# A change to a kernel

A Trainium2 kernel in Tile for eight cores. Each change is traced through the code before it is run; then its result is given, and at the end why.

## The inputs

From the reference program:

~~~python
D_MODEL = 1024
BATCH = 1
SEQ = 512
DEPTH = 1
N_META = 16
EPS = 1e-6
ATT_HEADS = 8
ATT_HEAD_DIM = 64
ATT_WIDTH = ATT_HEADS * ATT_HEAD_DIM
Q_BLOCK = 128
HGRN_HEADS = 8
HGRN_K = 128
HGRN_V = 128
HGRN_KEY_WIDTH = HGRN_HEADS * HGRN_K
HGRN_WIDTH = HGRN_HEADS * HGRN_V
HGRN_CHUNK = 64
N_GROUPS = 4
EXPERTS_PER_GROUP = 8
N_EXPERTS = N_GROUPS * EXPERTS_PER_GROUP
TOP_K = 2
EXPERT_FF = 512
MOE_BLOCK = 128
IN_SIZES = (ATT_WIDTH, ATT_WIDTH, ATT_WIDTH, ATT_HEADS, HGRN_KEY_WIDTH, HGRN_KEY_WIDTH, HGRN_WIDTH, HGRN_WIDTH, D_MODEL, D_MODEL)
IN_WIDTH = sum(IN_SIZES)
kernel_name = 'hybrid_fox_hgrn2_hier_moe_block'
_drawn_inputs = setup_float32
def setup_float32(seed: int = 0) -> dict:
    key = jax.random.key(0)
    ks = jax.random.split(key, 18)
    n = jax.random.normal
    f32 = jnp.float32
    return {
        'x': n(ks[0], (BATCH, SEQ, D_MODEL), f32),
        'meta_tokens': n(ks[1], (N_META, D_MODEL), f32),
        'norm_mix_w': 1.0 + 0.02 * n(ks[2], (DEPTH, D_MODEL), f32),
        'w_in': n(ks[3], (DEPTH, D_MODEL, IN_WIDTH), f32) * D_MODEL ** -0.5,
        'attn_forget_b': 3.0 + 0.5 * n(ks[4], (DEPTH, ATT_HEADS), f32),
        'hgrn_lb_logits': 0.1 * n(ks[5], (DEPTH + 1, HGRN_KEY_WIDTH), f32),
        'hgrn_norm_w': 1.0 + 0.02 * n(ks[6], (DEPTH, HGRN_V), f32),
        'w_attn_out': n(ks[7], (DEPTH, ATT_WIDTH, D_MODEL), f32) * ATT_WIDTH ** -0.5,
        'w_hgrn_out': n(ks[8], (DEPTH, HGRN_WIDTH, D_MODEL), f32) * HGRN_WIDTH ** -0.5,
        'w_o': n(ks[9], (DEPTH, D_MODEL, D_MODEL), f32) * D_MODEL ** -0.5,
        'norm_ffn_w': 1.0 + 0.02 * n(ks[10], (DEPTH, D_MODEL), f32),
        'w_router_group': n(ks[11], (DEPTH, D_MODEL, N_GROUPS), f32) * D_MODEL ** -0.5,
        'b_router_group': 0.01 * n(ks[12], (DEPTH, N_GROUPS), f32),
        'w_router_expert': n(ks[13], (DEPTH, D_MODEL, N_EXPERTS), f32) * D_MODEL ** -0.5,
        'b_router_expert': 0.01 * n(ks[14], (DEPTH, N_EXPERTS), f32),
        'w_expert_in': n(ks[15], (DEPTH, N_EXPERTS, D_MODEL, 2 * EXPERT_FF), f32) * D_MODEL ** -0.5,
        'w_expert_out': n(ks[16], (DEPTH, N_EXPERTS, EXPERT_FF, D_MODEL), f32) * EXPERT_FF ** -0.5,
        'norm_final_w': 1.0 + 0.02 * n(ks[17], (D_MODEL,), f32),
    }
def setup_float32(seed=0):
    import zlib
    import numpy as np
    out = dict(_drawn_inputs(seed))
    spreads = {}
    factors = {'norm_mix_w': 2.969,
     'hgrn_norm_w': 16.431,
     'b_router_group': 26.597,
     'b_router_expert': 27.175,
     'norm_final_w': 8.239,
     'norm_ffn_w': 5.762}
    for name, (base, spread) in spreads.items():
        noise = np.random.default_rng([zlib.crc32(name.encode()), seed]).standard_normal(out[name].shape)
        drawn = base * np.exp(spread * noise) if base else spread * noise
        out[name] = jnp.asarray(drawn.astype(out[name].dtype))
    for name, factor in factors.items():
        out[name] = (out[name] * factor).astype(out[name].dtype)
    return out
def setup_inputs():
    return {k: jnp.asarray(v).astype(jnp.bfloat16) for k, v in setup_float32(0).items()}
~~~

## The kernel

This version passes the check below. Parts that the changes do not touch are left out, as marked.

~~~python
import contextlib
import concourse.bass as bass
import concourse.tile as tile
from concourse import mybir
F32 = mybir.dt.float32
BF = mybir.dt.bfloat16
FH = mybir.dt.float16
ALU = mybir.AluOpType
AF = mybir.ActivationFunctionType
AX = mybir.AxisListType
EPS = 1e-6
GROUPS = [list(range(8))]
R8 = ("core_a", "core_b", "hbm")
def input_shard_spec():
    return {
        "w_expert_in": (None, R8, None, None),
        "w_expert_out": (None, R8, None, None),
    }
def kernel(tc, ins, outs):
    nc = tc.nc
    V, S, P, T, Y = nc.vector, nc.scalar, nc.gpsimd, nc.tensor, nc.sync
    out = outs[0]
# ... lines 23 to 28 left out
    ):
        pools = [es.enter_context(tc.psum_pool(name="ps", bufs=2))]
        def bank(dt=F32, name="b", tag="t"):
            return pools[-1].tile([128, 512 if dt == F32 else 1024], dt, tag=tag, name=name)
        def st(shape, dt=F32, name=None):
            return sb.tile(shape, dt, name=name)
        K = 1024
        def ot(off, shape, dt, name):
            return ov.tile(shape, dt, name=name, offset=off)
        def tt(name):
            return tp.tile([128, 528], F32, tag="T", name=name)
        S.add_instruction(mybir.InstLoadActFuncSet(name=nc.get_next_instruction_name(), act_func_set_id=6, ins=[], outs=[]))
        pid = nc.partition_id()
        x = ins["x"]
        xt = ot(81 * K, [128, 4, 1024], BF, "xt")
        xm = ot(89 * K, [16, 1024], BF, "xm")
        rows = st([19, 128], BF, "rows")
        for hf in range(2):
            cs_ = slice(hf * 512, hf * 512 + 512)
            Y.dma_start(out=xt[:, :, cs_], in_=x[0, :, cs_].rearrange("(j p) c -> p j c", p=128))
        S.dma_start(out=rows[0:8, :], in_=ins["norm_mix_w"][0, :].rearrange("(a p) -> a p", a=8))
        S.dma_start(out=xm[:], in_=ins["meta_tokens"][:, :])
        S.dma_start(out=rows[8:16, :], in_=ins["norm_ffn_w"][0, :].rearrange("(a p) -> a p", a=8))
        S.dma_start(out=rows[16:17, :], in_=ins["hgrn_norm_w"][:, :])
        S.dma_start(out=rows[17:19, :], in_=ins["hgrn_lb_logits"][:, bass.ds(pid * 128, 128)])
        w_in = ins["w_in"]
        wi = ot(48 * K, [128, 8, 961], BF, "wi")
        def wload(dst, base, n):
            Y.dma_start(
                out=wi[:, :, dst : dst + n],
                in_=w_in[0, :, bass.ds(pid * n + base, n)].rearrange("(k p) c -> p k c", p=128),
            )
        wload(128, 2568, 128)
        wload(0, 0, 64)
        wload(64, 512, 64)
        wload(256, 1544, 128)
        wload(384, 1024, 64)
        wload(448, 3592, 128)
        wload(576, 1536, 1)
        wload(577, 4616, 128)
        wload(705, 5640, 128)
        wload(833, 6664, 128)
        bfb = st([128, 1], BF, "bfb")
        Y.dma_start(out=bfb[:], in_=ins["attn_forget_b"][0:1, bass.ds(pid, 1)].to_broadcast([128, 1]))
        bff = st([128, 1], F32, "bff")
        P.tensor_copy(out=bff[:], in_=bfb[:])
        xown = st([128, 512], BF, "xown")
        for hf in range(2):
            Y.dma_start(out=xown[hf * 64 : hf * 64 + 64, :], in_=x[0, bass.ds(pid * 64, 64), hf * 512 : hf * 512 + 512])
        wat = ot(0, [128, 8, 1024], BF, "wat")
        for hf in range(2):
            Y.dma_start(out=wat[hf * 64 : hf * 64 + 64, :, :], in_=ins["w_attn_out"][0].rearrange("(h p) c -> p h c", p=64))
        whg = ot(16 * K, [128, 8, 1024], BF, "whg")
        Y.dma_start(out=whg[:], in_=ins["w_hgrn_out"][0].rearrange("(h p) c -> p h c", p=128))
        wo = ot(32 * K, [128, 8, 1024], BF, "wo")
        Y.dma_start(out=wo[:], in_=ins["w_o"][0].rearrange("(h p) c -> p h c", p=128))
        wr = st([128, 8, 36], BF, "wr")
        Y.dma_start(out=wr[:, :, 0:4], in_=ins["w_router_group"][0].rearrange("(k p) c -> p k c", p=128))
        Y.dma_start(out=wr[:, :, 4:36], in_=ins["w_router_expert"][0].rearrange("(k p) c -> p k c", p=128))
        brt = st([128, 36], BF, "brt")
        Y.dma_start(out=brt[:, 0:4], in_=ins["b_router_group"][0:1, :].to_broadcast([128, 4]))
        Y.dma_start(out=brt[:, 4:36], in_=ins["b_router_expert"][0:1, :].to_broadcast([128, 32]))
        wfb = st([128, 512], BF, "wfb")
        wlb = st([128, 512], BF, "wlb")
        nf = ins["norm_final_w"].rearrange("(a c) -> a c", a=1)
        for hf in range(2):
            Y.dma_start(out=wfb[hf * 64 : hf * 64 + 64, :], in_=ins["norm_ffn_w"][0:1, hf * 512 : hf * 512 + 512].to_broadcast([64, 512]))
            Y.dma_start(out=wlb[hf * 64 : hf * 64 + 64, :], in_=nf[0:1, hf * 512 : hf * 512 + 512].to_broadcast([64, 512]))
        we1, we2 = [], []
        def wexp(e, t1, t2):
            Y.dma_start(out=t1[:], in_=ins["w_expert_in"][0, e].rearrange("(k p) c -> p k c", p=128))
            Y.dma_start(out=t2[:], in_=ins["w_expert_out"][0, e].rearrange("(k p) c -> p k c", p=128))
            we1.append(t1)
            we2.append(t2)
# ... lines 103 to 111 left out
        identf = st([128, 128], F32, "identf")
        P.affine_select(identf[:], zf[:], pattern=[[-1, 128]], compare_op=ALU.not_equal, fill=1.0, base=0, channel_multiplier=1)
        identb = st([128, 128], BF, "identb")
        P.tensor_copy(out=identb[:], in_=identf[:])
        identh = st([128, 128], FH, "identh")
        P.tensor_copy(out=identh[:], in_=identf[:])
        negm = st([128, 128], BF, "negm")
        P.affine_select(negm[:], zf[:], pattern=[[-1, 128]], compare_op=ALU.is_ge, fill=-1e30, base=0, channel_multiplier=1)
        of = st([128, 128], F32, "of")
        P.memset(of[:], 1.0)
        hmask = st([128, 64], F32, "hmask")
        for hf in range(2):
            sl = slice(hf * 64, hf * 64 + 64)
            P.affine_select(hmask[sl, :], of[sl, 0:64], pattern=[[1, 64]], compare_op=ALU.is_ge, fill=0.0, base=0, channel_multiplier=-1)
        smask = st([128, 528], BF, "smask")
        P.memset(smask[:], 1.0)
        P.memset(smask[:, 0:528:64], 0.0)
        o128 = st([128, 128], BF, "o128")
        P.memset(o128[:], 1.0 / 128)
        pair = st([128, 2, 64], F32, "pair")
        for hf in range(2):
            P.tensor_tensor(out=pair[:, hf], in0=identf[:, 0:64], in1=identf[:, 64:128], op=ALU.add)
        P.tensor_scalar(pair[:], pair[:], 1.0 / 1024, None, ALU.mult)
        tri = st([128, 2, 64], BF, "tri")
# ... lines 136 to 139 left out
        iot = st([128, 64], F32, "iot")
        P.iota(iot[:], pattern=[[1, 64]], base=0, channel_multiplier=0, allow_small_or_imprecise_dtypes=True)
        man = es.enter_context(tc.manual_schedule(engines={mybir.EngineType.PE, mybir.EngineType.Activation, mybir.EngineType.DVE}))
        def B(i, dt=F32, name="b"):
            return pools[-1].tile([128, 512 if dt == F32 else 1024], dt, tag=f"B{i}", name=name, bufs=1)
        cols = st([128, 19], F32, "cols")
        junk = ot(91 * K, [128, 1024], BF, "junk")
        ss = st([128, 5], F32, "ss")
        V.memset(ss[:], 1.0)
        cs = st([128, 3, 9], F32, "cs")
        V.memset(cs[:], 0.0)
# ... lines 151 to 154 left out
        V.memset(zfa[:], 0.0)
        wz = ot(100 * K, [128, 512], BF, "wz")
        V.memset(wz[:], 0.0)
        warm = B(7, F32, "warm")
        for i in range(6):
            T.matmul(warm[:], wz[:, 0:128], wz[:], start=True, stop=True)
        pc = B(0, BF, "pc")
        T.transpose(pc[:, 0:8], rows[0:8, :], identb[0:8, 0:8])
        V.tensor_copy(out=cols[:, 0:8], in_=pc[:, 0:8])
        hh = ot(64 * K, [128, 8, 528], BF, "hh")
        hl = ot(64 * K + 8448, [128, 8, 528], BF, "hl")
        fh, qk, qh = B(0, F32, "fh"), B(1, F32, "qk"), B(2, F32, "qh")
        HP = (hh, hl)
        def trans(k):
            pt = B(3 + k % 3, BF, "pt")
            ks = slice(k * 128, k * 128 + 128)
            for j in range(4):
                T.transpose(pt[:, j * 128 : j * 128 + 128], xt[:, j, ks], identb[:])
            T.transpose(pt[:, 512:528], xm[:, ks], identb[0:16, 0:16])
            S.activation(hh[:, k, :], pt[:, 0:528], AF.Copy, scale=cols[:, k : k + 1])
            V.scalar_tensor_tensor(hl[:, k, :], pt[:, 0:528], cols[:, k : k + 1], hh[:, k, :], ALU.mult, ALU.subtract)
        def square(j):
            if j < 4:
                S.activation(junk[:], xt[:, j, :], AF.Square, accum_out=ss[:, j : j + 1])
            else:
                S.activation(junk[0:16, :], xm[:], AF.Square, accum_out=ss[0:16, 4:5])
        rst = st([128, 5], F32, "rst")
        trans(0)
        trans(1)
        for k in range(8):
            if k < 6:
                trans(k + 2)
            for i in range(2):
                for b, c0 in ((fh, 128), (qk, 0), (qh, 256)):
                    T.matmul(b[:], wi[:, k, c0 : c0 + 128], HP[i][:, k, 0:512], start=(k == 0 and i == 0), stop=(k == 7 and i == 1), skip_group_check=True)
            if 1 <= k < 6:
                square(k - 1)
        S.activation(rst[:], ss[:], AF.Ln, scale=1.0 / 1024, bias=epsc[:])
        S.activation(rst[:], rst[:], AF.Exp, scale=-0.5)
        rbc = st([128, 528], F32, "rbc")
        dg = ot(93 * K, [128, 5, 128], F32, "dg")
        for j in range(5):
            V.tensor_scalar(dg[:, j], identf[:], rst[:, j : j + 1], None, ALU.mult)
        pr = B(6, F32, "pr")
        pmt = B(5, F32, "pmt")
        for j in range(4):
            T.matmul(pr[:, j * 128 : j * 128 + 128], of[:], dg[:, j], start=True, stop=True)
        S.copy(rbc[:, 0:512], pr[:])
        T.matmul(pmt[:, 32:48], of[:], dg[:, 4, 0:16], start=True, stop=True)
        for gi, c0 in ((0, 128), (1, 0)):
            for k in range(8):
                for i in range(2):
                    T.matmul(pmt[:, gi * 16 : gi * 16 + 16], wi[:, k, c0 : c0 + 128], HP[i][:, k, 512:528], start=(k == 0 and i == 0), stop=(k == 7 and i == 1))
        pc2 = B(3, BF, "pc2")
        T.transpose(pc2[:, 0:19], rows[:], identb[0:19, 0:19])
        S.copy(rbc[:, 512:528], pmt[:, 32:48])
        vv = st([128, 5, 64], FH, "vv")
        vi = st([128, 5, 128], F32, "vi")
        vbank = {4: 4, 0: 3, 1: 6, 2: 7, 3: 5}
        pvb = {}
        def pv(j):
            n = 128 if j < 4 else 16
            b = pvb[j] = B(vbank[j], F32, f"pv{j}")
            for k in range(8):
                for i, h in enumerate(HP):
                    T.matmul(b[0:n, 0:193], h[:, k, j * 128 : j * 128 + n], wi[:, k, 384:577], start=(k == 0 and i == 0), stop=(k == 7 and i == 1))
        def pv_ev(j):
            n = 128 if j < 4 else 16
            b = pvb[j]
            S.activation(vv[0:n, j], b[0:n, 0:64], AF.Copy, scale=rst[0:n, j : j + 1])
            S.activation(vi[0:n, j], b[0:n, 64:192], AF.Copy, scale=rst[0:n, j : j + 1])
            V.tensor_scalar(zfa[0:n, j : j + 1], b[0:n, 192:193], rst[0:n, j : j + 1], bff[0:n], ALU.mult, ALU.add)
        def proj(i, c0, name):
            b = B(i, F32, name)
            def part(k0, k1):
                for k in range(k0, k1):
                    for i, h in enumerate(HP):
                        T.matmul(b[:], wi[:, k, c0 : c0 + 128], h[:, k, 0:512], start=(k == 0 and i == 0), stop=(k == 7 and i == 1), skip_group_check=True)
            return b, part
        V.tensor_copy(out=cols[:, 8:19], in_=pc2[:, 8:19])
        hnw = st([128, 1], F32, "hnw")
        wrp = st([128, 8, 36], F32, "wrp")
        V.tensor_scalar(hnw[:], cols[:, 16:17], 0.5, None, ALU.mult)
        P.tensor_tensor(out=wrp[:], in0=wr[:], in1=cols[:, 8:16].unsqueeze(2).to_broadcast([128, 8, 36]), op=ALU.mult)
        zfh = tt("zfh")
        V.tensor_tensor(out=zfh[:, 0:512], in0=fh[:], in1=rbc[:, 0:512], op=ALU.mult)
        V.tensor_tensor(out=zfh[:, 512:528], in0=pmt[:, 0:16], in1=rbc[:, 512:528], op=ALU.mult)
        lbc = st([128, 3], F32, "lbc")
        dl = st([128, 1], F32, "dl")
        el = st([128, 2], F32, "el")
        V.tensor_tensor(out=dl[:], in0=cols[:, 18:19], in1=cols[:, 17:18], op=ALU.subtract)
        S.activation(el[:, 0:1], dl[:], AF.Exp)
        S.activation(el[:, 1:2], dl[:], AF.Exp, scale=-1.0)
        sg = tt("sg")
        S.activation(sg[:], zfh[:], AF.Exp, scale=-1.0)
        V.tensor_tensor(out=qa[0:64, :], in0=qk[0:64, :], in1=rbc[0:64, 0:512], op=ALU.mult)
        V.tensor_scalar(el[:], el[:], 1.0, None, ALU.add)
        V.reciprocal(lbc[:, 0:2], el[:])
        V.tensor_scalar(lbc[:, 2:3], lbc[:, 1:2], -1.0, None, ALU.mult)
        pv(4)
        pv(0)
        V.tensor_scalar(sg[:], sg[:], 1e18, 1.0, ALU.min, ALU.add)
        S.activation(sg[:], sg[:], AF.Ln)
        S.activation(sg[:], sg[:], AF.Exp, scale=-1.0)
        lf = tt("lf")
        S.activation(lf[:], sg[:], AF.Ln, scale=lbc[:, 1:2], bias=lbc[:, 0:1])
        V.tensor_tensor(out=ka[0:64, 0:512], in0=qk[64:128, :], in1=rbc[64:128, 0:512], op=ALU.mult)
        V.tensor_tensor(out=ka[0:64, 512:528], in0=pmt[64:128, 16:32], in1=rbc[64:128, 512:528], op=ALU.mult)
        pv_ev(4)
        pv(1)
        kh = tt("kh")
        V.tensor_scalar(kh[:], sg[:], lbc[:, 2:3], lbc[:, 1:2], ALU.mult, ALU.add)
        bb = tt("bb")
        V.tensor_tensor_scan(bb[:], smask[:], lf[:], 0.0, ALU.mult, ALU.add)
        pv_ev(0)
        pv(2)
        db = tt("db")
        bv = bb[:, 0:512].rearrange("p (n c) -> p n c", c=64)
        V.tensor_tensor(out=db[:, 0:512].rearrange("p (n c) -> p n c", c=64), in0=bv, in1=bv[:, :, 31:32].to_broadcast([128, 8, 64]), op=ALU.subtract)
        V.tensor_tensor(out=db[:, 512:528], in0=bb[:, 512:528], in1=bb[:, 519:520].to_broadcast([128, 16]), op=ALU.subtract)
        V.tensor_scalar(db[:], db[:], 80.0, -80.0, ALU.min, ALU.max)
        ki = tt("ki")
        S.activation(ki[:], db[:], AF.Exp, scale=-1.0)
        e1 = tt("e1")[:, 0:512]
        S.activation(e1[:], db[:, 0:512], AF.Exp)
        pv_ev(1)
        pv(3)
        V.tensor_copy(out=cs[:, 0, 0:8], in_=bv[:, :, 31])
        V.tensor_copy(out=cs[:, 0, 8:9], in_=bb[:, 519:520])
        V.tensor_copy(out=cs[:, 1, 0:8], in_=bv[:, :, 63])
        V.tensor_copy(out=cs[:, 1, 8:9], in_=bb[:, 527:528])
        V.tensor_tensor(out=cs[:, 1], in0=cs[:, 1], in1=cs[:, 0], op=ALU.subtract)
        V.tensor_tensor(out=ki[:], in0=ki[:], in1=kh[:], op=ALU.mult)
        V.tensor_tensor(out=cs[:, 2, 0:7], in0=cs[:, 1, 0:7], in1=cs[:, 0, 1:8], op=ALU.add)
        V.tensor_tensor(out=cs[:, 2, 8:9], in0=cs[:, 1, 8:9], in1=cs[:, 0, 0:1], op=ALU.add)
        S.activation(cs[:, 2, :], cs[:, 2, :], AF.Exp)
        pv_ev(2)
        V.scalar_tensor_tensor(e1[:], rbc[:, 0:512], 128.0 ** -0.5, e1[:], ALU.mult, ALU.mult)
        qi = tt("qi")[:, 0:512]
        V.tensor_tensor(out=qi[:], in0=qh[:], in1=e1[:], op=ALU.mult)
        kit = ot(85 * K, [128, 5, 128], F32, "kit")
        pk = B(3, F32, "pk")
        for j in range(4):
            T.transpose(pk[:, j * 128 : j * 128 + 128], ki[:, j * 128 : j * 128 + 128], identf[:])
        pkm = B(4, F32, "pkm")
        T.transpose(pkm[0:16, 0:128], ki[:, 512:528], identf[:])
        pv_ev(3)
        la = st([128, 5], F32, "la")
        ab = st([128, 5], F32, "ab")
        V.scalar_tensor_tensor(ab[:], zfa[:], -1.0, zfa[:], ALU.mult, ALU.max)
        S.activation(ab[:], ab[:], AF.Exp, scale=-1.0)
        S.activation(ab[:], ab[:], AF.Ln, bias=1.0)
        V.scalar_tensor_tensor(la[:], zfa[:], 0.0, ab[:], ALU.min, ALU.subtract)
        S.copy(kit[0:16, 4], pkm[0:16, 0:128])
        S.copy(kit[:, 0:4], pk[:].rearrange("p (j c) -> p j c", j=4))
        pg, g_part = proj(1, 577, "pg")
        g_part(0, 2)
        prow = B(6, F32, "prow")
        prw2 = B(5, F32, "prw2")
        T.matmul(prw2[0:1, 0:16], la[0:16, 4:5], identf[0:16, 0:16], start=True, stop=True)
        for j in range(4):
            T.matmul(prow[0:1, j * 128 : j * 128 + 128], la[:, j : j + 1], identf[:], start=True, stop=True)
        crow = st([1, 528], F32, "crow")
        V.tensor_tensor_scan(crow[:, 512:528], of[0:1, 0:16], prw2[0:1, 0:16], 0.0, ALU.mult, ALU.add)
        V.tensor_tensor_scan(crow[:, 0:512], of[0:1, 0:1].to_broadcast([1, 512]), prow[0:1, :], crow[:, 527:528], ALU.mult, ALU.add)
        st_sc = ot(92 * K, [128, 8, 128], F32, "st_sc")
        uu = ot(96 * K, [128, 7, 128], F32, "uu")
        pm = B(4, F32, "pm")
        T.matmul(pm[:, 0:128], kit[0:16, 4], vi[0:16, 4], start=True, stop=True)
        S.activation(st_sc[:, 0], pm[:, 0:128], AF.Copy, scale=cs[:, 2, 8:9])
        S.activation(ka[64:65, :], crow[:], AF.Copy, scale=-8.0)
        pkv = [B(7, F32, "pkv0"), B(0, F32, "pkv1")]
        for j in range(4):
            for hf in range(2):
                sl = slice(hf * 64, hf * 64 + 64)
                if j * 2 + hf < 7:
                    T.matmul(pkv[hf][:, j * 128 : j * 128 + 128], kit[sl, j], vi[sl, j], start=True, stop=True)
        sc = ot(100 * K, [128, 4, 2, 64], F32, "sc")
        P.memset(sc[:], 0.0)
        psc = B(5, F32, "psc")
        for n in range(8):
            hf = n % 2
            T.matmul(psc[hf * 64 : hf * 64 + 64, (n // 2) * 64 : (n // 2) * 64 + 64], ki[:, n * 64 : n * 64 + 64], qi[:, n * 64 : n * 64 + 64], start=True, stop=True)
        def state(n):
            pv_ = pkv[n % 2][:, (n // 2) * 128 : (n // 2) * 128 + 128]
            if n == 0:
                V.tensor_tensor(out=uu[:, 0], in0=st_sc[:, 0], in1=pv_, op=ALU.add)
            else:
                V.scalar_tensor_tensor(uu[:, n], uu[:, n - 1], cs[:, 2, n - 1 : n], pv_, ALU.mult, ALU.add)
            S.activation(st_sc[:, n + 1], uu[:, n], AF.Copy, scale=cs[:, 2, n : n + 1])
        def scmask():
            for hf in range(2):
                sl = slice(hf * 64, hf * 64 + 64)
                V.tensor_tensor(out=sc[sl, :, hf, :], in0=psc[sl, 0:256].rearrange("p (j c) -> p j c", j=4), in1=hmask[sl, :].unsqueeze(1).to_broadcast([64, 4, 64]), op=ALU.mult)
        send = st([128, 8, 3, 64], BF, "send")
        recv = st([128, 8, 3, 64], BF, "recv")
        sbank = (3, 6, 2, 4)
        pbank = (3, 6, 2, 4)
        obank = (5, 3, 6, 2)
        A = {}
        def a_scores(i):
            w = 128 * (i + 1)
            qs_ = qa[:, i * 128 : i * 128 + 128]
            b = B(sbank[i], F32, f"sco{i}")
            bm = b[:, w : w + 16] if i < 3 else B(7, F32, "scm")[:, 0:16]
            T.matmul(b[:, 0:w], qs_, ka[:, 0:w], start=True, stop=False)
            T.matmul(b[:, w - 128 : w], identb[:], negm[:], start=False, stop=True)
            T.matmul(bm, qs_, ka[:, 512:528], start=True, stop=True)
            A[i] = dict(b=b, bm=bm, w=w)
        def a_max(i):
            a = A[i]
            mx = a["mx"] = st([128, 1], F32, f"mx{i}")
            if i < 3:
                V.tensor_reduce(mx[:], a["b"][:, 0 : a["w"] + 16], AX.X, ALU.max)
                V.tensor_scalar(mx[:], mx[:], -0.125, None, ALU.mult)
            else:
                mm = st([128, 1], F32, "mm")
                V.tensor_reduce(mm[:], a["bm"], AX.X, ALU.max)
                V.tensor_reduce(mx[:], a["b"][:], AX.X, ALU.max)
                V.tensor_scalar(mx[:], mx[:], mm[:], -0.125, ALU.max, ALU.mult)
        def a_exp(i):
            a = A[i]
            b, bm, w, mx = a["b"], a["bm"], a["w"], a["mx"]
            sm = a["sm"] = st([128, 2], F32, f"sm{i}")
            pp = a["pp"] = tp.tile([128, 528], FH, tag="pp", name=f"pp{i}", bufs=2)
            if i < 3:
                S.activation(pp[:, 0 : w + 16], b[:, 0 : w + 16], AF.Exp, scale=0.125, bias=mx[:], accum_out=sm[:, 0:1])
            else:
                S.activation(pp[:, 0:w], b[:, 0:w], AF.Exp, scale=0.125, bias=mx[:], accum_out=sm[:, 0:1])
                S.activation(pp[:, w : w + 16], bm, AF.Exp, scale=0.125, bias=mx[:], accum_out=sm[:, 1:2])
        def a_norm(i):
            a = A[i]
            w, sm, pp = a["w"], a["sm"], a["pp"]
            rs = st([128, 1], F32, f"rs{i}")
            if i < 3:
                V.reciprocal(rs[:], sm[:, 0:1])
            else:
                V.tensor_tensor(out=rs[:], in0=sm[:, 0:1], in1=sm[:, 1:2], op=ALU.add)
                V.reciprocal(rs[:], rs[:])
            V.tensor_scalar(pp[:, 0 : w + 16], pp[:, 0 : w + 16], rs[:], None, ALU.mult)
        def a_trans(i):
            a = A[i]
            w, pp = a["w"], a["pp"]
            ptp = B(pbank[i], FH, f"ptp{i}")
            for j in range(i + 1):
                T.transpose(ptp[:, j * 128 : j * 128 + 128], pp[:, j * 128 : j * 128 + 128], identh[:])
            T.transpose(ptp[0:16, 512:640], pp[:, w : w + 16], identh[:])
            pT = a["pT"] = tp.tile([128, 5, 128], FH, tag="pT", name=f"pT{i}", bufs=2)
            V.tensor_copy(out=pT[:, 0 : i + 1], in_=ptp[:, 0:w].rearrange("p (j c) -> p j c", c=128))
            S.copy(pT[0:16, 4], ptp[0:16, 512:640])
        def a_out(i):
            pT = A[i]["pT"]
            poa = A[i]["po"] = B(obank[i], F32, f"poa{i}")
            for j in range(i + 1):
                T.matmul(poa[0:64, 0:128], vv[:, j], pT[:, j], start=(j == 0), stop=False)
            T.matmul(poa[0:64, 0:128], vv[0:16, 4], pT[0:16, 4], start=False, stop=True)
        def a_send(i):
            pav = A[i]["po"][0:64, 0:128].rearrange("p (s c) -> p s c", c=64)
            S.copy(send[0:64, 2 * i : 2 * i + 2, 2, :], pav)
            V.tensor_tensor(out=send[64:128, 2 * i : 2 * i + 2, 2, :], in0=pav, in1=send[0:64, 2 * i : 2 * i + 2, 2, :], op=ALU.subtract)
        state(0)
        state(1)
        a_scores(0)
        scmask()
        state(2)
        a_max(0)
        a_exp(0)
        state(3)
        a_scores(1)
        state(4)
        a_max(1)
        a_norm(0)
        a_exp(1)
        state(5)
        state(6)
        a_scores(2)
        po = B(0, F32, "po")
        for j in range(4):
            T.matmul(po[:, j * 128 : j * 128 + 128], vi[:, j], sc[:, j].rearrange("p a c -> p (a c)"), start=True, stop=False)
            for hf in range(2):
                n = 2 * j + hf
                T.matmul(po[:, n * 64 : n * 64 + 64], st_sc[:, n], qi[:, n * 64 : n * 64 + 64], start=False, stop=(hf == 1))
        a_trans(0)
        a_norm(1)
        a_max(2)
        a_exp(2)
        a_scores(3)
        osq = st([128, 512], BF, "osq")
        S.activation(osq[:], po[:], AF.Square)
        g_part(2, 5)
        a_out(0)
        a_trans(1)
        pms = B(5, F32, "pms") if False else B(7, F32, "pms")
        a_max(3)
        a_exp(3)
        T.matmul(pms[:], o128[:], osq[:], start=True, stop=True)
        a_norm(2)
        a_send(0)
        ors = tt("ors")[:, 0:512]
        S.activation(ors[:], pms[:], AF.Ln, bias=epsc[:])
        S.activation(ors[:], ors[:], AF.Exp, scale=-0.5)
        g_part(5, 8)
        a_norm(3)
        a_out(1)
        a_trans(2)
        gz = tt("gz")[:, 0:512]
        V.tensor_tensor(out=gz[:], in0=pg[:], in1=rbc[:, 0:512], op=ALU.mult)
        S.activation(gz[:], gz[:], AF.Tanh, scale=0.5)
        og = tt("og")[:, 0:512]
        V.tensor_tensor(out=og[:], in0=po[:], in1=ors[:], op=ALU.mult)
        a_send(1)
        a_out(2)
        a_trans(3)
        V.tensor_scalar(gz[:], gz[:], 1.0, hnw[:], ALU.add, ALU.mult)
        V.tensor_tensor(out=og[:], in0=og[:], in1=gz[:], op=ALU.mult)
        ohv = og[:].rearrange("p (s c) -> p s c", c=64)
        S.copy(send[:, :, 0, :], ohv)
        V.tensor_tensor(out=send[:, :, 1, :], in0=ohv, in1=send[:, :, 0, :], op=ALU.subtract)
        a_send(2)
        ga, ga_part = proj(1, 705, "ga")
        ga_part(0, 2)
        a_out(3)
        a_send(3)
        with tc.collective(replica_groups=GROUPS, shared_outs=[recv[:]], sems=1) as cc:
            (r,) = cc.sems
            inc = cc.remote_dma_broadcast_einops(recv[:], send[:], remote_sem=r, rearrange="R p S a f -> S p R a f")
            cc.wait_inc(r, inc, acquire=[recv[:]])
        ga_part(2, 8)
        gb, gb_part = proj(0, 833, "gb")
        gb_part(0, 8)
        gsend = ot(81 * K, [128, 8, 2, 64], F32, "gsend")
        grecv = st([128, 8, 2, 64], F32, "grecv")
        for gi, b in ((0, ga), (1, gb)):
            gt = tt(f"gt{gi}")[:, 0:512]
            V.tensor_tensor(out=gt[:], in0=b[:], in1=rbc[:, 0:512], op=ALU.mult)
            S.activation(gt[:], gt[:], AF.Tanh, scale=0.5)
            V.tensor_scalar(gsend[:, :, gi, :], gt[:].rearrange("p (s c) -> p s c", c=64), 0.5, 0.5, ALU.mult, ALU.add)
        with tc.collective(replica_groups=GROUPS, shared_outs=[grecv[:]], sems=1) as cc:
            (r,) = cc.sems
# ... lines 494 to 497 left out
        we1.append(we1_1)
        we2.append(ot(96 * K, [128, 4, 1024], BF, "we2_1"))
        Y.dma_start(out=we2[1][:], in_=ins["w_expert_out"][0, 1].rearrange("(k p) c -> p k c", p=128))
        for e in range(2, 4):
            o = (48 + 24 * (e - 2)) * K
            we1.append(ot(o, [128, 8, 1024], BF, f"we1_{e}"))
            we2.append(ot(o + 16 * K, [128, 4, 1024], BF, f"we2_{e}"))
        def late(parts, gate):
            for t, src, e, a, b in parts:
                P.tensor_copy(out=t[0:1, a, 0:1], in_=gate)
                Y.dma_start(out=t[:, a:b], in_=ins[src][0, e, a * 128 : b * 128].rearrange("(k p) c -> p k c", p=128))
# ... lines 509 to 514 left out
        for q in range(2):
            ya = bank(F32, "ya", "b")
            yh = bank(F32, "yh", "c")
            for mi in range(4):
                m_ = q * 4 + mi
                ms = slice(m_ * 128, m_ * 128 + 128)
                for h in range(8):
                    T.matmul(ya[:, mi * 64 : mi * 64 + 64], wat[:, h, ms], recv[:, h, 2, :], start=(h == 0), stop=(h == 7))
# ... lines 523 to 542 left out
        V.tensor_tensor(out=hm[:], in0=ph[:], in1=xown[:], op=ALU.add)
        def tok_rstd(src, nm):
            sq = tt(nm + "sq")[:, 0:512]
            s1 = st([128, 1], F32, nm + "s1")
            S.activation(sq[:], src, AF.Square, accum_out=s1[:])
            pq = bank(F32, nm + "pq")
            T.matmul(pq[:, 0:1], pair[:].rearrange("p a b -> p (a b)"), s1[:], start=True, stop=True)
            rr = st([128, 1], F32, nm + "rr")
            V.tensor_scalar(s1[:], pq[:, 0:1], EPS, None, ALU.add)
            P.tensor_tensor(out=rr[:], in0=s1[:], in1=mhalf[:], op=ALU.pow)
            return rr
# ... lines 554 to 577 left out
        V.tensor_tensor(out=es[:], in0=lg[:, 4:36].rearrange("p (g e) -> p g e", g=4), in1=gk[:].unsqueeze(2).to_broadcast([128, 4, 8]), op=ALU.add)
# ... lines 579 to 600 left out
        V.tensor_copy(out=go[:], in_=eg[:, :, bass.ds(vpid * 4, 4)])
# ... lines 602 to 610 left out
        V.tensor_tensor(out=po2[:], in0=po2[:], in1=pp_[:, 0:32], op=ALU.add)
# ... lines 612 to 685 left out
        V.tensor_tensor(out=hfin[:], in0=pf[:], in1=hm[:], op=ALU.add)
# ... lines 687 to 695 left out
        for hf in range(2):
            Y.dma_start(out=ov[hf], in_=fall[hf * 64 : hf * 64 + 64])
~~~

## The check

Each version is built for the chip and then run in the instruction-level simulator with its race detector on. The run must end, and the outputs must be finite and agree with the reference within bounds. A version can fail by a data race, a semaphore race, a deadlock, NaN or inf, wrong values, a read of memory that it has not written, or a refusal by the build. The simulator fills memory that was never written with NaN and refuses most reads of bytes that still belong to an earlier tile. Tile gives a tile its slot at its first write; tiles of one tag take their slots in the order in which the code first writes them, while other ready work may be reordered; a deadlock over slots is found when the kernel is built. The race detector takes semaphore waits and drains, with what follows from them, as order. Queue order serves between TensorE's matmuls and transposes, except in the row-tile case below; on another engine it does not order a compute instruction's write after an earlier compute instruction's read, whatever the distance. It also counts as data races, when nothing orders them, two engines on one PSUM bank and 32-partition quadrant, reads included; two matmuls from different row tiles of one tiling mode into one bank and quadrant; and two Pool instructions in which different Q7 cores both read or both write the same 16 partitions, the cores being counted from each operand's start partition. A wait on an engine's compute instruction covers its earlier compute instructions. Most reads of SBUF or PSUM bytes last written under another tensor's name are refused, padding included.

## Change 1, to the kernel above

~~~diff
--- before.py
+++ after.py
@@ -43,8 +43,8 @@
         xt = ot(81 * K, [128, 4, 1024], BF, "xt")
         xm = ot(89 * K, [16, 1024], BF, "xm")
         rows = st([19, 128], BF, "rows")
-        for hf in range(2):
-            cs_ = slice(hf * 512, hf * 512 + 512)
+        for qd in range(4):
+            cs_ = slice(qd * 256, qd * 256 + 256)
             Y.dma_start(out=xt[:, :, cs_], in_=x[0, :, cs_].rearrange("(j p) c -> p j c", p=128))
         S.dma_start(out=rows[0:8, :], in_=ins["norm_mix_w"][0, :].rearrange("(a p) -> a p", a=8))
         S.dma_start(out=xm[:], in_=ins["meta_tokens"][:, :])
@@ -61,10 +61,10 @@
         wload(128, 2568, 128)
         wload(0, 0, 64)
         wload(64, 512, 64)
-        wload(256, 1544, 128)
         wload(384, 1024, 64)
         wload(448, 3592, 128)
         wload(576, 1536, 1)
+        wload(256, 1544, 128)
         wload(577, 4616, 128)
         wload(705, 5640, 128)
         wload(833, 6664, 128)
@@ -156,61 +156,74 @@
         wz = ot(100 * K, [128, 512], BF, "wz")
         V.memset(wz[:], 0.0)
         warm = B(7, F32, "warm")
-        for i in range(6):
+        for i in range(7):
             T.matmul(warm[:], wz[:, 0:128], wz[:], start=True, stop=True)
         pc = B(0, BF, "pc")
         T.transpose(pc[:, 0:8], rows[0:8, :], identb[0:8, 0:8])
         V.tensor_copy(out=cols[:, 0:8], in_=pc[:, 0:8])
         hh = ot(64 * K, [128, 8, 528], BF, "hh")
         hl = ot(64 * K + 8448, [128, 8, 528], BF, "hl")
-        fh, qk, qh = B(0, F32, "fh"), B(1, F32, "qk"), B(2, F32, "qh")
+        fh, qk = B(0, F32, "fh"), B(1, F32, "qk")
         HP = (hh, hl)
         def trans(k):
-            pt = B(3 + k % 3, BF, "pt")
+            pt = B((3, 4, 6)[k % 3], BF, "pt")
             ks = slice(k * 128, k * 128 + 128)
             for j in range(4):
                 T.transpose(pt[:, j * 128 : j * 128 + 128], xt[:, j, ks], identb[:])
-            T.transpose(pt[:, 512:528], xm[:, ks], identb[0:16, 0:16])
-            S.activation(hh[:, k, :], pt[:, 0:528], AF.Copy, scale=cols[:, k : k + 1])
-            V.scalar_tensor_tensor(hl[:, k, :], pt[:, 0:528], cols[:, k : k + 1], hh[:, k, :], ALU.mult, ALU.subtract)
-        def square(j):
-            if j < 4:
-                S.activation(junk[:], xt[:, j, :], AF.Square, accum_out=ss[:, j : j + 1])
-            else:
-                S.activation(junk[0:16, :], xm[:], AF.Square, accum_out=ss[0:16, 4:5])
+            S.activation(hh[:, k, 0:512], pt[:, 0:512], AF.Copy, scale=cols[:, k : k + 1])
+            V.scalar_tensor_tensor(hl[:, k, 0:512], pt[:, 0:512], cols[:, k : k + 1], hh[:, k, 0:512], ALU.mult, ALU.subtract)
         rst = st([128, 5], F32, "rst")
-        trans(0)
-        trans(1)
+        pmx = B(5, BF, "pmx")
+        def kstep(k):
+            for i in range(2):
+                for b, c0 in ((fh, 128), (qk, 0)):
+                    T.matmul(b[:], wi[:, k, c0 : c0 + 128], HP[i][:, k, 0:512], start=(k == 0 and i == 0), stop=(k == 7 and i == 1), skip_group_check=True)
+        for k in range(4):
+            trans(k)
+        kstep(0)
+        trans(4)
         for k in range(8):
-            if k < 6:
-                trans(k + 2)
-            for i in range(2):
-                for b, c0 in ((fh, 128), (qk, 0), (qh, 256)):
-                    T.matmul(b[:], wi[:, k, c0 : c0 + 128], HP[i][:, k, 0:512], start=(k == 0 and i == 0), stop=(k == 7 and i == 1), skip_group_check=True)
-            if 1 <= k < 6:
-                square(k - 1)
+            T.transpose(pmx[:, k * 16 : k * 16 + 16], xm[:, k * 128 : k * 128 + 128], identb[0:16, 0:16])
+        kstep(1)
+        trans(5)
+        S.activation(junk[:], xt[:, 0, :], AF.Square, accum_out=ss[:, 0:1])
+        S.activation(junk[0:16, :], xm[:], AF.Square, accum_out=ss[0:16, 4:5])
+        kstep(2)
+        trans(6)
+        S.activation(junk[:], xt[:, 1, :], AF.Square, accum_out=ss[:, 1:2])
+        kstep(3)
+        trans(7)
+        S.activation(junk[:], xt[:, 2, :], AF.Square, accum_out=ss[:, 2:3])
+        junk2 = ot(102 * K, [128, 1024], BF, "junk2")
+        V.scalar_tensor_tensor(junk2[:], xt[:, 3, :], 1.0, xt[:, 3, :], ALU.mult, ALU.mult, accum_out=ss[:, 3:4])
+        xms = st([128, 8, 16], F32, "xms")
+        V.tensor_tensor(out=xms[:], in0=pmx[:, 0:128].rearrange("p (k c) -> p k c", k=8), in1=cols[:, 0:8].unsqueeze(2).to_broadcast([128, 8, 16]), op=ALU.mult)
+        V.tensor_copy(out=hh[:, :, 512:528], in_=xms[:])
+        V.tensor_tensor(out=hl[:, :, 512:528], in0=xms[:], in1=hh[:, :, 512:528], op=ALU.subtract)
         S.activation(rst[:], ss[:], AF.Ln, scale=1.0 / 1024, bias=epsc[:])
         S.activation(rst[:], rst[:], AF.Exp, scale=-0.5)
         rbc = st([128, 528], F32, "rbc")
         dg = ot(93 * K, [128, 5, 128], F32, "dg")
         for j in range(5):
             V.tensor_scalar(dg[:, j], identf[:], rst[:, j : j + 1], None, ALU.mult)
+        for k in range(4, 8):
+            kstep(k)
+        pmt = B(5, F32, "pmt")
+        for gi, c0 in ((0, 128), (1, 0)):
+            for k in range(8):
+                for i in range(2):
+                    T.matmul(pmt[:, gi * 16 : gi * 16 + 16], wi[:, k, c0 : c0 + 128], HP[i][:, k, 512:528], start=(k == 0 and i == 0), stop=(k == 7 and i == 1))
         pr = B(6, F32, "pr")
-        pmt = B(5, F32, "pmt")
         for j in range(4):
             T.matmul(pr[:, j * 128 : j * 128 + 128], of[:], dg[:, j], start=True, stop=True)
         S.copy(rbc[:, 0:512], pr[:])
         T.matmul(pmt[:, 32:48], of[:], dg[:, 4, 0:16], start=True, stop=True)
-        for gi, c0 in ((0, 128), (1, 0)):
-            for k in range(8):
-                for i in range(2):
-                    T.matmul(pmt[:, gi * 16 : gi * 16 + 16], wi[:, k, c0 : c0 + 128], HP[i][:, k, 512:528], start=(k == 0 and i == 0), stop=(k == 7 and i == 1))
-        pc2 = B(3, BF, "pc2")
+        pc2 = B(7, BF, "pc2")
         T.transpose(pc2[:, 0:19], rows[:], identb[0:19, 0:19])
         S.copy(rbc[:, 512:528], pmt[:, 32:48])
         vv = st([128, 5, 64], FH, "vv")
         vi = st([128, 5, 128], F32, "vi")
-        vbank = {4: 4, 0: 3, 1: 6, 2: 7, 3: 5}
+        vbank = {4: 4, 0: 3, 1: 6, 2: 7, 3: 2}
         pvb = {}
         def pv(j):
             n = 128 if j < 4 else 16
@@ -251,8 +264,9 @@
         V.tensor_scalar(el[:], el[:], 1.0, None, ALU.add)
         V.reciprocal(lbc[:, 0:2], el[:])
         V.tensor_scalar(lbc[:, 2:3], lbc[:, 1:2], -1.0, None, ALU.mult)
-        pv(4)
-        pv(0)
+        for j in (4, 0, 1, 2, 3):
+            pv(j)
+        qh, qh_part = proj(0, 256, "qh")
         V.tensor_scalar(sg[:], sg[:], 1e18, 1.0, ALU.min, ALU.add)
         S.activation(sg[:], sg[:], AF.Ln)
         S.activation(sg[:], sg[:], AF.Exp, scale=-1.0)
@@ -260,14 +274,12 @@
         S.activation(lf[:], sg[:], AF.Ln, scale=lbc[:, 1:2], bias=lbc[:, 0:1])
         V.tensor_tensor(out=ka[0:64, 0:512], in0=qk[64:128, :], in1=rbc[64:128, 0:512], op=ALU.mult)
         V.tensor_tensor(out=ka[0:64, 512:528], in0=pmt[64:128, 16:32], in1=rbc[64:128, 512:528], op=ALU.mult)
-        pv_ev(4)
-        pv(1)
         kh = tt("kh")
         V.tensor_scalar(kh[:], sg[:], lbc[:, 2:3], lbc[:, 1:2], ALU.mult, ALU.add)
         bb = tt("bb")
         V.tensor_tensor_scan(bb[:], smask[:], lf[:], 0.0, ALU.mult, ALU.add)
+        pv_ev(4)
         pv_ev(0)
-        pv(2)
         db = tt("db")
         bv = bb[:, 0:512].rearrange("p (n c) -> p n c", c=64)
         V.tensor_tensor(out=db[:, 0:512].rearrange("p (n c) -> p n c", c=64), in0=bv, in1=bv[:, :, 31:32].to_broadcast([128, 8, 64]), op=ALU.subtract)
@@ -277,8 +289,6 @@
         S.activation(ki[:], db[:], AF.Exp, scale=-1.0)
         e1 = tt("e1")[:, 0:512]
         S.activation(e1[:], db[:, 0:512], AF.Exp)
-        pv_ev(1)
-        pv(3)
         V.tensor_copy(out=cs[:, 0, 0:8], in_=bv[:, :, 31])
         V.tensor_copy(out=cs[:, 0, 8:9], in_=bb[:, 519:520])
         V.tensor_copy(out=cs[:, 1, 0:8], in_=bv[:, :, 63])
@@ -288,16 +298,8 @@
         V.tensor_tensor(out=cs[:, 2, 0:7], in0=cs[:, 1, 0:7], in1=cs[:, 0, 1:8], op=ALU.add)
         V.tensor_tensor(out=cs[:, 2, 8:9], in0=cs[:, 1, 8:9], in1=cs[:, 0, 0:1], op=ALU.add)
         S.activation(cs[:, 2, :], cs[:, 2, :], AF.Exp)
+        pv_ev(1)
         pv_ev(2)
-        V.scalar_tensor_tensor(e1[:], rbc[:, 0:512], 128.0 ** -0.5, e1[:], ALU.mult, ALU.mult)
-        qi = tt("qi")[:, 0:512]
-        V.tensor_tensor(out=qi[:], in0=qh[:], in1=e1[:], op=ALU.mult)
-        kit = ot(85 * K, [128, 5, 128], F32, "kit")
-        pk = B(3, F32, "pk")
-        for j in range(4):
-            T.transpose(pk[:, j * 128 : j * 128 + 128], ki[:, j * 128 : j * 128 + 128], identf[:])
-        pkm = B(4, F32, "pkm")
-        T.transpose(pkm[0:16, 0:128], ki[:, 512:528], identf[:])
         pv_ev(3)
         la = st([128, 5], F32, "la")
         ab = st([128, 5], F32, "ab")
@@ -305,15 +307,22 @@
         S.activation(ab[:], ab[:], AF.Exp, scale=-1.0)
         S.activation(ab[:], ab[:], AF.Ln, bias=1.0)
         V.scalar_tensor_tensor(la[:], zfa[:], 0.0, ab[:], ALU.min, ALU.subtract)
+        V.scalar_tensor_tensor(e1[:], rbc[:, 0:512], 128.0 ** -0.5, e1[:], ALU.mult, ALU.mult)
+        qh_part(0, 4)
+        kit = ot(85 * K, [128, 5, 128], F32, "kit")
+        pk = B(3, F32, "pk")
+        for j in range(4):
+            T.transpose(pk[:, j * 128 : j * 128 + 128], ki[:, j * 128 : j * 128 + 128], identf[:])
+        pkm = B(4, F32, "pkm")
+        T.transpose(pkm[0:16, 0:128], ki[:, 512:528], identf[:])
         S.copy(kit[0:16, 4], pkm[0:16, 0:128])
         S.copy(kit[:, 0:4], pk[:].rearrange("p (j c) -> p j c", j=4))
-        pg, g_part = proj(1, 577, "pg")
-        g_part(0, 2)
         prow = B(6, F32, "prow")
         prw2 = B(5, F32, "prw2")
         T.matmul(prw2[0:1, 0:16], la[0:16, 4:5], identf[0:16, 0:16], start=True, stop=True)
         for j in range(4):
             T.matmul(prow[0:1, j * 128 : j * 128 + 128], la[:, j : j + 1], identf[:], start=True, stop=True)
+        qh_part(4, 8)
         crow = st([1, 528], F32, "crow")
         V.tensor_tensor_scan(crow[:, 512:528], of[0:1, 0:16], prw2[0:1, 0:16], 0.0, ALU.mult, ALU.add)
         V.tensor_tensor_scan(crow[:, 0:512], of[0:1, 0:1].to_broadcast([1, 512]), prow[0:1, :], crow[:, 527:528], ALU.mult, ALU.add)
@@ -323,18 +332,18 @@
         T.matmul(pm[:, 0:128], kit[0:16, 4], vi[0:16, 4], start=True, stop=True)
         S.activation(st_sc[:, 0], pm[:, 0:128], AF.Copy, scale=cs[:, 2, 8:9])
         S.activation(ka[64:65, :], crow[:], AF.Copy, scale=-8.0)
-        pkv = [B(7, F32, "pkv0"), B(0, F32, "pkv1")]
+        pkv = [B(7, F32, "pkv0"), B(2, F32, "pkv1")]
         for j in range(4):
             for hf in range(2):
                 sl = slice(hf * 64, hf * 64 + 64)
                 if j * 2 + hf < 7:
                     T.matmul(pkv[hf][:, j * 128 : j * 128 + 128], kit[sl, j], vi[sl, j], start=True, stop=True)
+        pg, g_part = proj(1, 577, "pg")
+        g_part(0, 2)
+        qi = tt("qi")[:, 0:512]
+        V.tensor_tensor(out=qi[:], in0=qh[:], in1=e1[:], op=ALU.mult)
         sc = ot(100 * K, [128, 4, 2, 64], F32, "sc")
         P.memset(sc[:], 0.0)
-        psc = B(5, F32, "psc")
-        for n in range(8):
-            hf = n % 2
-            T.matmul(psc[hf * 64 : hf * 64 + 64, (n // 2) * 64 : (n // 2) * 64 + 64], ki[:, n * 64 : n * 64 + 64], qi[:, n * 64 : n * 64 + 64], start=True, stop=True)
         def state(n):
             pv_ = pkv[n % 2][:, (n // 2) * 128 : (n // 2) * 128 + 128]
             if n == 0:
@@ -348,15 +357,15 @@
                 V.tensor_tensor(out=sc[sl, :, hf, :], in0=psc[sl, 0:256].rearrange("p (j c) -> p j c", j=4), in1=hmask[sl, :].unsqueeze(1).to_broadcast([64, 4, 64]), op=ALU.mult)
         send = st([128, 8, 3, 64], BF, "send")
         recv = st([128, 8, 3, 64], BF, "recv")
-        sbank = (3, 6, 2, 4)
-        pbank = (3, 6, 2, 4)
-        obank = (5, 3, 6, 2)
+        sbank = (3, 6, 4, 0)
+        pbank = (3, 6, 4, 0)
+        obank = (3, 6, 4, 0)
         A = {}
         def a_scores(i):
             w = 128 * (i + 1)
             qs_ = qa[:, i * 128 : i * 128 + 128]
             b = B(sbank[i], F32, f"sco{i}")
-            bm = b[:, w : w + 16] if i < 3 else B(7, F32, "scm")[:, 0:16]
+            bm = b[:, w : w + 16] if i < 3 else B(5, F32, "scm")[:, 0:16]
             T.matmul(b[:, 0:w], qs_, ka[:, 0:w], start=True, stop=False)
             T.matmul(b[:, w - 128 : w], identb[:], negm[:], start=False, stop=True)
             T.matmul(bm, qs_, ka[:, 512:528], start=True, stop=True)
@@ -412,66 +421,71 @@
             pav = A[i]["po"][0:64, 0:128].rearrange("p (s c) -> p s c", c=64)
             S.copy(send[0:64, 2 * i : 2 * i + 2, 2, :], pav)
             V.tensor_tensor(out=send[64:128, 2 * i : 2 * i + 2, 2, :], in0=pav, in1=send[0:64, 2 * i : 2 * i + 2, 2, :], op=ALU.subtract)
+        a_scores(0)
         state(0)
         state(1)
-        a_scores(0)
-        scmask()
-        state(2)
         a_max(0)
         a_exp(0)
+        psc = B(5, F32, "psc")
+        for n in range(8):
+            hf = n % 2
+            T.matmul(psc[hf * 64 : hf * 64 + 64, (n // 2) * 64 : (n // 2) * 64 + 64], ki[:, n * 64 : n * 64 + 64], qi[:, n * 64 : n * 64 + 64], start=True, stop=True)
+        state(2)
         state(3)
         a_scores(1)
-        state(4)
+        scmask()
         a_max(1)
         a_norm(0)
         a_exp(1)
+        state(4)
         state(5)
         state(6)
         a_scores(2)
-        po = B(0, F32, "po")
+        po = B(2, F32, "po")
         for j in range(4):
             T.matmul(po[:, j * 128 : j * 128 + 128], vi[:, j], sc[:, j].rearrange("p a c -> p (a c)"), start=True, stop=False)
             for hf in range(2):
                 n = 2 * j + hf
                 T.matmul(po[:, n * 64 : n * 64 + 64], st_sc[:, n], qi[:, n * 64 : n * 64 + 64], start=False, stop=(hf == 1))
-        a_trans(0)
+            if j == 1:
+                a_trans(0)
         a_norm(1)
         a_max(2)
         a_exp(2)
-        a_scores(3)
         osq = st([128, 512], BF, "osq")
         S.activation(osq[:], po[:], AF.Square)
-        g_part(2, 5)
+        g_part(2, 4)
+        a_scores(3)
+        pms = B(7, F32, "pms")
+        T.matmul(pms[:], o128[:], osq[:], start=True, stop=True)
+        a_trans(1)
         a_out(0)
-        a_trans(1)
-        pms = B(5, F32, "pms") if False else B(7, F32, "pms")
         a_max(3)
-        a_exp(3)
-        T.matmul(pms[:], o128[:], osq[:], start=True, stop=True)
         a_norm(2)
-        a_send(0)
         ors = tt("ors")[:, 0:512]
         S.activation(ors[:], pms[:], AF.Ln, bias=epsc[:])
         S.activation(ors[:], ors[:], AF.Exp, scale=-0.5)
-        g_part(5, 8)
-        a_norm(3)
+        a_exp(3)
+        g_part(4, 8)
         a_out(1)
         a_trans(2)
+        og = tt("og")[:, 0:512]
+        V.tensor_tensor(out=og[:], in0=po[:], in1=ors[:], op=ALU.mult)
+        a_norm(3)
+        a_send(0)
         gz = tt("gz")[:, 0:512]
         V.tensor_tensor(out=gz[:], in0=pg[:], in1=rbc[:, 0:512], op=ALU.mult)
         S.activation(gz[:], gz[:], AF.Tanh, scale=0.5)
-        og = tt("og")[:, 0:512]
-        V.tensor_tensor(out=og[:], in0=po[:], in1=ors[:], op=ALU.mult)
+        ga, ga_part = proj(1, 705, "ga")
+        a_trans(3)
+        a_out(2)
         a_send(1)
-        a_out(2)
-        a_trans(3)
         V.tensor_scalar(gz[:], gz[:], 1.0, hnw[:], ALU.add, ALU.mult)
         V.tensor_tensor(out=og[:], in0=og[:], in1=gz[:], op=ALU.mult)
         ohv = og[:].rearrange("p (s c) -> p s c", c=64)
         S.copy(send[:, :, 0, :], ohv)
         V.tensor_tensor(out=send[:, :, 1, :], in0=ohv, in1=send[:, :, 0, :], op=ALU.subtract)
         a_send(2)
-        ga, ga_part = proj(1, 705, "ga")
         ga_part(0, 2)
         a_out(3)
         a_send(3)
@@ -480,7 +494,7 @@
             inc = cc.remote_dma_broadcast_einops(recv[:], send[:], remote_sem=r, rearrange="R p S a f -> S p R a f")
             cc.wait_inc(r, inc, acquire=[recv[:]])
         ga_part(2, 8)
-        gb, gb_part = proj(0, 833, "gb")
+        gb, gb_part = proj(2, 833, "gb")
         gb_part(0, 8)
         gsend = ot(81 * K, [128, 8, 2, 64], F32, "gsend")
         grecv = st([128, 8, 2, 64], F32, "grecv")
~~~

### Trace

1. Hunks in order.
   - `xt` loads in four 256-column DMAs; the `wload(256,…)` for `qh` moves later.
   - `warm` gets 7 matmuls. `qh` leaves bank 2; `trans` uses banks 3, 4, 6 and only columns 0:512. New: `pmx` (bank 5), `junk2` at 102K, `xms` in `sb`, `kstep`. `pmt` precedes `pr`; `pc2` goes to bank 7; `pv` 3 goes to bank 2.
   - All `pv` run together; `qh` becomes `proj(0,256)`, in two parts. `pv_ev`, `kit`, `qi`, `pg` and `psc` move.
   - `pkv1` goes to bank 2, `scm` to 5, `po` to 2, scores/ptp/poa to (3,6,4,0), `gb` to 2.
   - The attention order changes; `og` is first written before `gz`.

2. Python names. `scmask` reads `psc`, bound later but before `scmask()` is called. `proj` is defined before `qh, qh_part = proj(0, 256, "qh")`. `square` has no caller left in the printed lines. `i` inside `part` shadows the bank number only after `B(i,…)` has run.

3. Is every column of `hh`/`hl` written before it is read? `trans(k)` writes 0:512 for k=0..7. Columns 512:528 come from `V.tensor_copy(out=hh[:, :, 512:528], in_=xms[:])` and the following subtract. `pmx[:, 0:128]` is filled by eight 16-column transposes (k=0 at 0:16, k=7 at 112:128), each of an even count on a 4-byte boundary, so the 2-byte transposes land in place. `pmt` and `pv(4)` read 512:528 later in the code, so tracked dependencies hold them. The value is x·w in fp32 split into high and low, as before.

4. Operands. `xms` takes one PSUM input and one SBUF input on VectorE; the Trainium skill allows one tensor input from PSUM. `junk2` takes `xt[:, 3, :]` twice, both from partition 0, with an fp32 accumulator into `ss[:, 3:4]`. Does this accumulator sum? The skill says VectorE ops can have an accumulator output but does not state how this op folds; a sum is the plain reading, and this stays as some risk. All five `ss` columns are written (0, 1, 2, 4 by ScalarE, 3 by VectorE) before the `Ln`.

5. Does `junk2` overlap live data? 2048 bytes at 102K end at 104K. Printed neighbours: `wz` 100–101K, `sc` 100–102K, `uu` 96–99.5K, `st_sc` 92–96K. `we2_1` at 96K spans 8 KiB, to 104K, so the pool reaches that far; its DMA comes later and rewrites the bytes. Any hidden tile there lies in left-out lines. `kit` (85–87.5K) overlaps `xt`, whose last reader `junk2` is much earlier on VectorE than anything that `kit` needs. `xms` adds 512 bytes.

6. Early banks. `trans` 0..7 take 3,4,6,3,4,6,3,4. TensorE runs trans 0–3, kstep 0, trans 4, pmx, kstep 1, trans 5, and so on. trans 3 needs bank 3 from trans 0, whose readers `hh[0]` and `hl[0]` stand first on ScalarE and VectorE. `fh` (bank 0) waits for the `cols[:, 0:8]` copy. `pmt` (5) waits for `xms`; ahead of that on VectorE are only hl 0–7 and `junk2`, which need no later TensorE work. `pr` (6) follows trans 5. `pc2` (7) follows `warm`.

7. Projection banks. `pv`: 4 after trans 7, 3 after trans 6, 6 after the `pr` copy, 7 after the `cols[:, 8:19]` copy, 2 fresh. Could the five `pv` in a row block on their evictions? Each has its own bank, so none waits for a `pv_ev`. `qh` is first written in bank 0 after `zfh` has read `fh`. `pk`(3), `pkm`(4), `prw2`(5), `prow`(6) follow `pv_ev(0)`, `pv_ev(4)`, the `ka[0:64, 512:528]` read and `pv_ev(1)`. VectorE runs la, e1, crow, qi: crow needs prow and qi needs `qh_part(4, 8)`, which TensorE issues next. No cycle. `pkv0`(7) and `pkv1`(2) follow `pv_ev(2)` and `pv_ev(3)`. `pg`(1) follows the `qa` and `ka` reads of `qk`.

8. Row tiles. `pkv[hf]` takes only `kit[sl]` of its own half: partitions 0–63 into bank 7, 64–127 into bank 2. Thus no two row tiles share a bank there. `po` in bank 2 comes after states 1, 3 and 5 have read `pkv1`.

9. Attention, queue by queue.
   - TensorE: scores0, psc, scores1, scores2, po j0–1, trans0, po j2–3, g(2,4), scores3, pms, trans1, out0, g(4,8), out1, trans2, trans3, out2, ga(0,2), out3.
   - VectorE: state 0, 1, max0, state 2, 3, scmask, max1, norm0, state 4–6, pT0, norm1, max2, pT1, max3, norm2, pT2, og, norm3, send0, gz, pT3, send1, and the rest.
   - ScalarE: st 1, 2, exp0, st 3, 4, exp1, st 5–7, pT0, exp2, osq, pT1, ors, exp3, pT2, send0, tanh, pT3, send1, and the rest.

10. Can `po` with `a_trans(0)` inside it stall? j0–1 need `st_sc` 0–3 and `sc`; trans0 needs norm0; j2–3 need `st_sc` 4–7, which ScalarE issues before its pT0 copy. j=1's start clears flags in bank 2 only after j=0 has ended, and `ptp0` is in bank 3. It holds.

11. `pp` has two slots. pp2 in exp2 needs trans0, which depends on nothing from exp2. pp3 in exp3 needs trans1; TensorE reaches that after `pms`, which needs osq, earlier on ScalarE than exp3. `pT` likewise: pT2 needs out0, issued before trans2; pT3 needs out1, issued before trans3.

12. Late banks. scores3 (0) needs the `qi` read; `scm` (5) needs `scmask`; `pms` (7) needs state 6. poa0..3 follow ptp0..3, whose two pT copies precede. trans3 needs norm3, which needs exp3 and stands behind `og`; `og` needs `ors`, before exp3 on ScalarE. `ga` (1) waits for `gz` reading `pg`; `gz` waits for send0, not for `ga`. `gb` (2) follows `osq` and `og`. The dependency graph has no cycle.

13. Tag "T" order changes only to ors, og, gz. Its buffer count is left out. Even three slots would serve: kh, bb, db, then bb frees through the `cs` copies; later ki and e1 are gone before `og`, and ors frees once `og` is computed, before `gz`. Both readers of shared PSUM banks remain under tracked order.

14. Weighing. No certain fault was found. The riskiest new access is the `junk2` scalar_tensor_tensor with its accumulator and its place at 102K; `we2.append(ot(96 * K, …))` shows that the pool extends to 104K. For the schedule, the tightest place is exp3 against trans1, closed by osq being issued ahead of exp3. A pass is expected, with residual risk in that accumulator and in hidden tiles.

Verdict before the run: it passes the check (chance of passing: 82 in 100).

### Result

The version passed the check.

## Why change 1 passed

A near version deadlocked:

~~~text
concourse.bass_interp.DeadlockException: Deadlock detected!
Tile pms_709 (needed by I-710, InstMatmult from kernel.py::460) is waiting for a slot of tag 'B7' of pool 'ps' (bufs=1); all of that tag's slots are held by scm_705.
If the tiles on a line above must be live at the same time, raise bufs= for their tag or give some of them another tag.
Core 0, ins I-712, InstMatmult from kernel.py::409 deadlocked waiting for instruction I-710, InstMatmult from kernel.py::460 to start in instruction I-712
Core 0, ins I-713, InstMatmult from kernel.py::409 deadlocked waiting for instruction I-712, InstMatmult from kernel.py::409 to start in instruction I-713
[cut]
~~~

From that version to this one:

~~~diff
--- before.py
+++ after.py
@@ -360,5 +360,5 @@
         sbank = (3, 6, 4, 0)
         pbank = (3, 6, 4, 0)
-        obank = (5, 3, 6, 4)
+        obank = (3, 6, 4, 0)
         A = {}
         def a_scores(i):
@@ -366,5 +366,5 @@
             qs_ = qa[:, i * 128 : i * 128 + 128]
             b = B(sbank[i], F32, f"sco{i}")
-            bm = b[:, w : w + 16] if i < 3 else B(7, F32, "scm")[:, 0:16]
+            bm = b[:, w : w + 16] if i < 3 else B(5, F32, "scm")[:, 0:16]
             T.matmul(b[:, 0:w], qs_, ka[:, 0:w], start=True, stop=False)
             T.matmul(b[:, w - 128 : w], identb[:], negm[:], start=False, stop=True)
~~~

The place most likely to break is bank 7 around the last score block. The deciding rule comes from the message: tag `B7` has one slot, so `pms` cannot be written while `scm` holds it.

In the near version, `a_scores(3)` put `scm` in `B7`. The next TensorE work is `T.matmul(pms[:], o128[:], osq[:], start=True, stop=True)`, ahead of `a_trans(1)`. `scm` is read by `a_max(3)` and, last, by the second activation in `a_exp(3)`. On VectorE `a_max(3)` stands behind the copy of `pT1`, which needs `a_trans(1)`; on ScalarE `a_exp(3)` stands behind `S.activation(ors[:], pms[:], …)`. Both lead back to `pms`.

The message names `pms_709`, `B7` and holder `scm_705`. It shows I-712 waiting for I-710 and I-713 for I-712, and is then cut, so the legs through VectorE and ScalarE are likely.

Here `B(5, F32, "scm")` takes the bank of `psc`, freed by `scmask()`, and for its slot `pms` waits only for `state(6)`, the last reader of `pkv0`; its operand `osq` comes from ScalarE work issued ahead of `exp3`. Both precede.

With `scm` in bank 5, the old `obank` would have made `poa0` wait there for `scm`; by the queues of step 9 that wait closes no cycle (not run).

The original kernel also shared `B7`, but issued the `pms` matmul after `a_trans(1)`, `a_max(3)` and `a_exp(3)`.

On a chip. No chip run of this version is shown, and a pass in the simulator leaves that open.

The trace in hindsight. Step 12 decided it: "`scm` (5) needs `scmask`; `pms` (7) needs state 6", with the queues of step 9, which recount correctly. It did not single out this bank choice as the risk; step 14 put `junk2` first.

Step 6 is false in "ahead of that on VectorE are only hl 0–7 and `junk2`": the printed memsets and the copy into `cols[:, 0:8]` also precede `xms`, so `hl[0]` does not "stand first" on VectorE either. That copy needs the earlier `pc` transpose, so the conclusion stands.

Steps 5 and 13 rested partly on left-out lines: possible tiles near 102K and the count of tag "T". Step 4 assumed that the accumulator sums. The pass settles these doubts for the simulator only.

To carry over. When a matmul moves ahead of other work on an in-order queue, check every reader of its single-slot PSUM tag's previous tile: none may stand, on its own engine, behind work that needs that matmul or a later TensorE instruction.
